# A change to a kernel

A Trainium2 kernel in Tile. Each change is traced through the code before it is run; then its result is given, and at the end why.

## The inputs

From the reference program:

~~~python
D_MODEL = 2048
BATCH = 1
SEQ = 512
DEPTH = 1
CHUNK = 64
D_RWKV = D_MODEL // 2
D_HGRN = D_MODEL - D_RWKV
RWKV_HEAD = 64
RWKV_HEADS = D_RWKV // RWKV_HEAD
DECAY_RANK = max(32, int(round(1.8 * D_RWKV ** 0.5 / 32)) * 32)
A_RANK = max(32, int(round(1.8 * D_RWKV ** 0.5 / 32)) * 32)
VRES_RANK = max(32, int(round(1.3 * D_RWKV ** 0.5 / 32)) * 32)
HGRN_EXPAND = 128
HGRN_HEADS = D_HGRN // HGRN_EXPAND
HGRN_HEAD_V = D_HGRN // HGRN_HEADS
RWKV_COLS = 4 * D_RWKV + DECAY_RANK + A_RANK
HGRN_COLS = 4 * D_HGRN
IN_COLS = RWKV_COLS + HGRN_COLS
ALPHA = (2 * DEPTH) ** 0.25
BETA = (8 * DEPTH) ** -0.25
LN_EPS = 1e-5
GN_EPS = 64e-5
RMS_EPS = 1e-5
LB_FLOOR = 1e-30
kernel_name = "rwkv7_hgrn2_parallel_deepnorm"
~~~

The reference program's inputs, by name, type and shape:

~~~text
x: float32 [1, 512, 2048]
w_in: float32 [1, 2048, 8320]
shift_mu: float32 [1, 4224]
w_decay0: float32 [1, 1024]
w_decay_up: float32 [1, 64, 1024]
a0: float32 [1, 1024]
a_up: float32 [1, 64, 1024]
k_k: float32 [1, 1024]
k_a: float32 [1, 1024]
r_k: float32 [1, 1024]
ln_x_w: float32 [1, 1024]
ln_x_b: float32 [1, 1024]
v_mix0: float32 [0, 1024]
v_mix_down: float32 [0, 1024, 32]
v_mix_up: float32 [0, 32, 1024]
lb_logits: float32 [1, 1024]
g_norm_w: float32 [1, 1024]
w_out: float32 [1, 2048, 2048]
ln_w: float32 [1, 2048]
ln_b: float32 [1, 2048]
~~~

## The kernel

This version passes the check below. Parts that the changes do not touch are left out, as marked.

~~~python
import math
import concourse.bass as bass
import concourse.tile as tile
from concourse import mybir
from concourse._compat import with_exitstack
F32 = mybir.dt.float32
F32R = mybir.dt.float32r
U8 = mybir.dt.uint8
AF = mybir.ActivationFunctionType
ALU = mybir.AluOpType
AX = mybir.AxisListType
PSUM = bass.MemoryType.PSUM
P = 128
T = 512
D = 2048
KT = D // P
DR = 1024
NPAIR = 8
NHEAD = 8
C = 64
NCH = T // C
LEVELS = (1, 2, 4, 8, 16)
DECAY = math.exp(-0.5)
ALPHA = 2.0 ** 0.25
LN_EPS = 1e-5
GN_EPS = 64e-5
RMS_EPS = 1e-5
HALF = 1024
PC_MU, PC_W0, PC_A0, PC_KK, PC_KA, PC_RK, PC_GW, PC_GB, PC_LB, PC_HW, NPC = (
    0, 33, 41, 49, 57, 65, 73, 81, 89, 97, 105)
def _order():
    o = [("w", 0)]
    for g in range(NPAIR // 2):
        for p in (2 * g, 2 * g + 1):
            o += [("k", p), ("r", p), ("v", p)]
            if g:
                o.append(("z", p - 2))
        o += [("q", 2 * g), ("f", 2 * g), ("q", 2 * g + 1), ("f", 2 * g + 1)]
        if g % 2 == 0:
            o.append(("i", g // 2))
        o += [("g", 2 * g), ("g", 2 * g + 1)]
    return o + [("z", NPAIR - 2), ("z", NPAIR - 1)]
SETS = {AF.Sigmoid: ("sigmoid",), AF.Tanh: ("exp", "sigmoid"), AF.Exp: ("exp",)}
class Plan:
    AFTER = {"pe": 0.2, "act": 0.145, "dve": 0.13, "pool": 0.06, "dma": 0.0, None: 0.1}
    TO_PE = 0.12
    LEAD = -0.35
    SLACK = 0.6
    EARLY = 0.5
    def __init__(self, room):
        self.clock = {"pe": 0.0, "dve": 0.0, "act": 0.0, "pool": 0.0, "dma": 0.0}
        self.table = None
        self.narrow = False
        self.queues = []
        self.ready, self.busy, self.banks = {}, {}, set()
        self.room = room
        self.slots = {tag: [(0, 0.0)] * n for tag, n in room.items()}
        self.count, self.used = 0, {}
    def start(self, e, op):
        t = 0.0
        for r in op.reads:
            t = max(t, self.seen(r, e))
            if r in self.banks:
                t = max(t, self.done(r, e))
        for w in op.writes:
            t = max(t, self.done(w, e))
        return t
    def done(self, name, e):
        x, by = self.busy.get(name, (0.0, e))
        return (0.0 if e == "pe" else x) if by == e else x + self.AFTER[by]
    def seen(self, name, e):
        x, by = self.ready.get(name, (-1.0, None))
        if by == e == "pe":
            return x
        return x + self.AFTER[by] + (self.TO_PE if e == "pe" else 0.0)
    def turn(self, narrow):
        return 0.0 if narrow == self.narrow else 0.1 if narrow else 0.25
    def best(self, op):
        c = []
        for e, cost, f in op.ways:
            if op.table and self.table not in op.table:
                cost += 1.3
            r = self.start(e, op)
            s = max(r, self.clock[e]) + (self.turn(op.narrow) if e == "pe" else 0.0)
            c.append((s + cost, s, r, e, f))
        return min(c, key=lambda x: x[0])
    def issue(self, op, way=None):
        end, s, r, e, f = way or self.best(op)
        f()
        if e == "pe":
            self.narrow = op.narrow
        if op.table and self.table not in op.table:
            self.table = op.table[0]
        self.clock[e] = end
# ... lines 95 to 100 left out
        for x in op.reads:
            if self.busy.get(x, (0.0, e))[0] <= end:
                self.busy[x] = (end, e)
    def fetched(self, tile, size):
        self.clock["dma"] = max(self.clock["dma"], self.clock["pe"]) + size * 128 / 360e3
        self.ready[tile.tensor.name] = (self.clock["dma"] + 2.0, "dma")
    def queue(self):
        self.queues.append([])
        return self.queues[-1]
    def add(self, queue, gen):
        queue.append([gen, None, False])
    def free(self, tag, n=1):
        return len(self.slots[tag]) >= n
    def step(self, th):
        now = self.clock["pe"]
        gen, item, held = th
# ... lines 117 to 136 left out
    def pump(self):
        moved = False
        for q in self.queues:
            while q and self.step(q[0]):
                moved = True
                if q[0][0] is None:
                    q.pop(0)
        return moved
    def until(self, test):
        idle = 0
        while not test():
            if self.pump():
                idle = 0
            else:
                self.clock["pe"] += 0.05
                idle += 1
                if idle > 4000:
                    raise RuntimeError("no thread can go on")
    def run(self, gen):
        for item in gen:
            if callable(item):
                self.until(item)
            else:
                self.issue(item)
class Op:
    def __init__(self, ways, reads, writes, table=None, narrow=False):
        def key(ap):
            return getattr(ap, "tensor", ap).name
        self.ways, self.table, self.narrow = ways, table, narrow
        self.reads, self.writes = [key(a) for a in reads], [key(a) for a in writes]
@with_exitstack
def mixer_kernel(ctx, tc, x_t, x_r, w_all, par, up, ln_wb, consts, hmask, out):
    nc = tc.nc
    pe, sc_e, dve, pool = nc.tensor, nc.scalar, nc.vector, nc.gpsimd
    cpool = ctx.enter_context(tc.tile_pool(name="cpool", bufs=1))
    spool = ctx.enter_context(tc.tile_pool(name="spool", bufs=1))
    ppool = ctx.enter_context(tc.tile_pool(name="ppool", bufs=1, space=PSUM))
    dpool = ctx.enter_context(tc.tile_pool(name="dpool", bufs=1, space=bass.MemoryType.DRAM))
    ctx.enter_context(tc.manual_schedule())
    uid = [0]
    def nm(s):
        uid[0] += 1
        return f"{s}{uid[0]}"
    PBUFS = {"main": 4, "acc": 2, "mix": 2}
    BUFS = {"t": 20, "q4": 6, "big": 1, "inv": 2, "ia": 1, "g": 4, "wr": 2, "wh": 3, "wl": 3, "pf": 1,
            "pc": 4, "up": 1, "uph": 1, "mv": 4, "rs": 8, "z": 6, "bt": 4, "bd": 4, "rt": 2, "sm": 2, "ksq": 2, "tot": 4, "nr": 2}
    plan = Plan({**BUFS, **PBUFS})
    tags = {}
    def st(tag, shape, dt=F32):
        return spool.tile(shape, dt, tag=tag, name=nm(tag), bufs=BUFS[tag])
    def take(tag, shape=(P, T), dt=F32):
        if not plan.free(tag):
            raise RuntimeError(f"no room: {tag}")
        slot = min(plan.slots[tag])
        plan.slots[tag].remove(slot)
        if tag in PBUFS:
            t = ppool.tile(list(shape), dt, tag=tag, name=nm(tag), bufs=PBUFS[tag])
            plan.banks.add(t.tensor.name)
        else:
            t = st(tag, list(shape), dt)
        name = t.tensor.name
        plan.busy[name] = (slot[1], None)
        tags[name] = tag
        return t
    def drop(*tiles):
        for t in tiles:
            name = t.tensor.name
            plan.slots[tags.pop(name)].append((plan.used.get(name, plan.count), plan.busy[name][0]))
    def room(**need):
        return lambda: all(plan.free(tag, n) for tag, n in need.items())
    def has(S, *names):
        return lambda: all(n in S for n in names)
    def landed(*tiles):
        names = [getattr(t, "tensor", t).name for t in tiles]
        def test():
            now = plan.clock["pe"] + plan.LEAD
            if not plan.free("mix") or min(plan.slots["mix"])[1] + 0.15 > now:
                return False
            return all(n in plan.ready and plan.seen(n, "pe") <= now for n in names)
        return test
    def size(ap):
        n = 1
        for s in ap.shape[1:]:
            n *= s
        return n
    def mm(o, l, r, start=True, stop=True, **kw):
        m, n = size(l), size(r)
        narrow = m < P or l.shape[0] < P
        if r.dtype == F32R:
            cost = n / 2400 + 0.0135
        elif narrow:
            cost = 0.025 if m <= 32 else 0.09 if m <= 64 else 0.16
        else:
            cost = n / 600 + 0.005
        return Op([("pe", cost, lambda: pe.matmul(o, l, r, start=start, stop=stop, **kw))], [l, r], [o],
                  narrow=narrow)
    def tr(o, i):
        return Op([("pe", 0.11, lambda: pe.transpose(o, i, ident))], [i], [o])
    def moved(o, i):
        return 0.1 if o.shape[0] < P else 0.0
    def act_way(o, i, f, scale=1.0, bias=0.0):
        cost = 0.09 + size(o) * 0.00085 + moved(o, i) + (0.06 if isinstance(scale, bass.AP) else 0.0)
        if f == AF.Copy:
            return "act", cost, lambda: sc_e.activation(o, i, f, scale=scale)
        return "act", cost, lambda: sc_e.activation(o, i, f, scale=scale, bias=bias)
    def act(o, i, f, scale=1.0, bias=0.0):
        return Op([act_way(o, i, f, scale, bias)], [i], [o], SETS.get(f))
    def dve_op(reads, o, f, n=None, per=0.00104, base=0.07):
        return Op([("dve", base + (n or size(o)) * per, f)], reads, [o])
    def tt(o, a, b, f=ALU.mult):
        return dve_op([a, b], o, lambda: dve.tensor_tensor(o, a, b, f),
                      base=0.16 if o.shape[0] < P and size(o) == C and o.tensor.name in tags else 0.07)
    def ts(o, a, s1, s2, f1, f2=None):
        if f2 is None:
            return dve_op([a], o, lambda: dve.tensor_scalar(o, a, s1, None, f1), per=0.0008)
        return dve_op([a], o, lambda: dve.tensor_scalar(o, a, s1, s2, f1, f2), per=0.0008)
    def stt(o, a, s, b, f1, f2):
        return dve_op([a, b], o, lambda: dve.scalar_tensor_tensor(o, a, s, b, f1, f2), per=0.00113,
                      base=0.085 if o.shape[0] == P else 0.25 if size(o) == C else 0.165)
    def red(o, i):
        return dve_op([i], o, lambda: dve.tensor_reduce(o, i, AX.X, ALU.add), size(i))
    def cpred(o, m, i):
        return dve_op([i], o, lambda: dve.copy_predicated(o, m, i))
    def dtr(o, i):
        return dve_op([i], o, lambda: dve.transpose(o, i), per=0.0019)
    def dve_tt_way(o, a, b, f=ALU.mult):
        return "dve", 0.08 + size(o) * 0.00105, lambda: dve.tensor_tensor(o, a, b, f)
    def pool_tt_way(o, a, b, f=ALU.mult):
        return "pool", 0.1 + size(o) * 0.0029, lambda: pool.tensor_tensor(o, a, b, f)
    def pool_tt(o, a, b, f):
        return Op([pool_tt_way(o, a, b, f)], [a, b], [o])
    def rsqrt(o, i):
        return Op([("pool", 0.25 + size(o) * 0.19,
                    lambda: pool.tensor_tensor(o, i, mhalf[:, : size(o)], ALU.pow))], [i], [o])
    def memset(o, v):
        return Op([("pool", 0.1, lambda: pool.memset(o, v))], [], [o])
    def copy(o, i, scale=1.0):
        if scale != 1.0:
            f = lambda: dve.tensor_scalar(o, i, scale, None, ALU.mult)
        else:
            f = lambda: dve.tensor_copy(o, i)
        return Op([act_way(o, i, AF.Copy, scale), ("dve", 0.075 + size(o) * 0.00105 + moved(o, i), f)], [i], [o])
    splits = plan.queue()
    evacs = plan.queue()
    def split(hi, lo, raw):
        yield act(hi, raw, AF.Copy)
        yield tt(lo, raw, hi.bitcast(F32), ALU.subtract)
    def wide(tag):
        return spool.tile([P, T], F32R, tag=tag, name=nm(tag), bufs=KT)
    xh, xl = [wide("xh") for _ in range(KT)], [wide("xl") for _ in range(KT)]
    raws, parts = {}, {}
    nload = w_all.shape[0]
    QT = HALF // 2
    def load(j):
        if j < nload:
            raws[j] = st("wr", [P, HALF])
            nc.sync.dma_start(raws[j], w_all[j])
            plan.fetched(raws[j], 4 * HALF)
    def ready(i, tags=("wh", "wl")):
        if i < 2 * nload and i not in parts:
            parts[i] = tuple(st(t, [P, QT], F32R) for t in tags)
            def run():
                yield from split(*parts[i], raws[i // 2][:, i % 2 * QT : i % 2 * QT + QT])
                if i % 2:
                    load(i // 2 + 2)
            plan.add(splits, run())
    def three(ps, lh, ll, rh, rl, first, last):
        n = size(rh)
        for i, (l, r) in enumerate(((lh, rh), (lh, rl), (ll, rh))):
            plan.clock["pe"] += n / 2400 + 0.0135 + plan.turn(False)
            plan.narrow = False
            pe.matmul(ps, l, r, start=first and i == 0, stop=last and i == 2)
            plan.pump()
        if last:
            plan.ready[ps.tensor.name] = plan.busy[ps.tensor.name] = (plan.clock["pe"], "pe")
    def by_now(t):
        n = t.tensor.name
        return n in plan.ready and plan.seen(n, "pe") <= plan.clock["pe"] + plan.LEAD
    def part(i, width):
        ready(i)
        hi, lo = parts[i]
        plan.until(lambda: by_now(lo))
        return (hi.rearrange("p (k c) -> p k c", c=width), lo.rearrange("p (k c) -> p k c", c=width))
    def main_ps(tags=("main",)):
        def test():
            now = plan.clock["pe"]
            return [t for t in tags if plan.free(t) and min(plan.slots[t])[1] + 0.15 <= now]
        plan.until(test)
        return take(min(test(), key=lambda t: min(plan.slots[t])[1]))
    def proj(u, hook=None):
        ps = main_ps()
        for j in range(4):
            if hook:
                hook(j)
            hi, lo = part(4 * u + j, P)
            for kk in range(4):
                if kk == 1:
                    ready(4 * u + j + 1)
                if kk == 2:
                    ready(4 * u + j + 2)
                k = 4 * j + kk
                three(ps, hi[:, kk], lo[:, kk], xh[k], xl[k], k == 0, k == KT - 1)
        return ps
    def rows(q, width, lh, ll, fin, order=range(KT), hook=None, tags=("main",), early=None):
        pss = []
        per = QT // width
        for j in range(KT // per):
            if hook:
                hook(j)
            hi, lo = part(q + j, width)
            for t in range(4):
                if j == 0:
                    pss.append(main_ps(tags)[:, :width])
                if early:
                    for i in early[j][t - 1 : t]:
                        ready(q + i, ("t", "t") if i in IN_T else ("wh", "wl"))
                elif 0 < t < 3:
                    ready(q + j + t)
                sl = slice(t * P, t * P + P)
                for kk in range(per):
                    n = j * per + kk
                    k = order[n]
                    three(pss[t], lh[k][:, sl], ll[k][:, sl], hi[:, kk], lo[:, kk], n == 0, n == KT - 1)
                if j == KT // per - 1:
                    fin(t, pss[t])
    nunit = [0]
    def unit(n=1):
        u = nunit[0]
        nunit[0] += n
        return u
    cst = cpool.tile([P, 3 * P + 32], F32, tag="cst", name="cst")
# ... lines 368 to 371 left out
    reset = cpool.tile([P, T], mybir.dt.bfloat16, tag="reset", name="reset")
    ones_r = cpool.tile([P, P], F32R, tag="ones_r", name="ones_r")
    hm = cpool.tile([P, 16 * len(LEVELS)], U8, tag="hm", name="hm")
    pr = cpool.tile([P, NPC], F32, tag="pr", name="pr")
    om = cpool.tile([P, 33], F32, tag="om", name="om")
    half = cpool.tile([P, 8, 8], F32, tag="half", name="half")
    mhalf = cpool.tile([P, 8], F32, tag="mhalf", name="mhalf")
    lw = cpool.tile([P, 6, 8], F32, tag="lw", name="lw")
    olb, lbm = lw[:, 4], lw[:, 5]
    HW0, HA0, HKA, HRK, HGW, HGB, HHW, HOKA = range(8)
    def hcol(i, p):
        return half[:, i, p : p + 1]
    def pcol(base, p):
        return pr[:, base + p : base + p + 1]
    def constants():
        raw = st("ksq", [P, T])[:, : 16 * len(LEVELS)]
        for t, a in ((pr, par), (cst, consts), (raw, hmask)):
            nc.sync.dma_start(t, a)
            plan.fetched(t, 4 * size(t))
        yield ts(om, pr[:, PC_MU : PC_MU + 33], -1.0, 1.0, ALU.mult, ALU.add)
        for i, c in enumerate((PC_W0, PC_A0, PC_KA, PC_RK, PC_GW, PC_GB, PC_HW)):
            yield ts(half[:, i], pr[:, c : c + 8], 0.5, None, ALU.mult)
        yield ts(half[:, HOKA], half[:, HKA], -1.0, 1.0, ALU.mult, ALU.add)
        yield memset(mhalf, -0.5)
        yield memset(reset, 1.0)
        yield memset(reset[:, ::C], 0.0)
        yield dve_op([raw], hm, lambda: dve.tensor_copy(hm, raw))
        yield act(ones_r, ones_blk, AF.Copy)
    def lower_bounds():
        l = pr[:, PC_LB : PC_LB + 8]
        yield tt(lw[:, 0], l, l, ALU.max)
        yield tt(lw[:, 1], l, lw[:, 0], ALU.subtract)
        yield act(lw[:, 1], lw[:, 1], AF.Exp)
        yield dve_op([lw], lw, lambda: dve.reciprocal(lw[:, 2], lw[:, 1]), 8)
        yield tt(lw[:, 2], lw[:, 2], lw[:, 1])
        yield tt(lw[:, 3], lw[:, 2], lw[:, 2], ALU.subtract)
        yield ts(lw[:, 4], lw[:, 3], -1.0, 1.0, ALU.mult, ALU.add)
        yield ts(lw[:, 5], lw[:, 3], 1e-30, None, ALU.max)
    def chunks(t):
        return t.rearrange("p (c s) -> p c s", s=C)
    asking = [NPAIR + NHEAD // 2]
    def evac_room(n=1):
        return lambda: plan.free("t", n + (4 if asking[0] else 0))
    def shift(ps, col, put):
        def run():
            yield evac_room()
            t = take("t")
            yield act(t, ps, AF.Identity, scale=om[:, col : col + 1])
            yield stt(t[:, 1:], ps[:, : T - 1], pcol(PC_MU, col), t[:, 1:], ALU.mult, ALU.add)
            drop(ps)
            put(t)
        plan.add(evacs, run())
    gated = [None] * KT
    SPILL = (0, 1, 2, 3, 4, 5, 8, 9, 10, 11, 12, 13)
    spill = dpool.tile([len(SPILL), P, T], F32, tag="spill", name="spill")
    def put_gated(k, g):
        gated[k] = g
        if k in SPILL:
            def run():
                yield lambda: by_now(g)
                nc.sync.dma_start(spill[SPILL.index(k)], g)
                drop(g)
            plan.add(stores, run())
    scores = {}
    ups = []
    def next_up():
        if len(ups) < NPAIR:
            upw = take("up", [P, 2, P])
            nc.sync.dma_start(upw, up[len(ups)])
            plan.fetched(upw, 8 * P)
            ups.append(upw)
# ... lines 443 to 446 left out
        yield room(t=3, q4=2, uph=1, pf=1, rs=1, ksq=1)
# ... lines 448 to 467 left out
        yield Op([act_way(sg, sg, AF.Identity, bias=1.0),
                  ("dve", 0.08 + T * 0.0008, lambda: dve.tensor_scalar(sg, sg, 1.0, None, ALU.add))], [sg], [sg])
# ... lines 470 to 475 left out
        yield act(kx2, k, AF.Identity, scale=pcol(PC_KK, p))
        yield landed(kx2)
        pss = take("mix")
# ... lines 479 to 483 left out
        rs = take("rs", [P, 8])
# ... lines 485 to 489 left out
        yield act(sg, sg, AF.Exp, scale=DECAY / 2)
# ... lines 491 to 537 left out
        yield room(ksq=2)
# ... lines 539 to 542 left out
        yield mm(psb, ones_r, rh, stop=False)
        yield mm(psb, ones_r, rl, start=False)
# ... lines 545 to 548 left out
    def rwkv_invert(sc):
        yield room(inv=2)
# ... lines 551 to 569 left out
        yt = tmp[32:64].rearrange("p (i f) -> p i f", f=32)
        def quarters(prod):
            yield landed(sc, tmp)
            pt = take("mix")
            pq = pt.rearrange("p (i f) -> p i f", f=32)
            for j in range(8):
                for g in range(4):
                    yield mm(pq[32 * g : 32 * g + 32, j], *prod(8 * g + j))
            return pt, [pq[32 * g : 32 * g + 32, :8] for g in range(4)]
# ... lines 579 to 587 left out
    def rwkv_scan(S, half, sc):
        yield has(S, "v")
        yield room(z=3, bt=2, bd=2, rt=1)
# ... lines 591 to 594 left out
        bank = {}
        def both(c, of):
            i = half * 16 + 2 * c
            return sc[:, of, i : i + 2].rearrange("p h t -> p (h t)")
        def block(ps, h, o=0):
            return ps[hc[h], o + h * 64 : o + h * 64 + 64]
        def turn(c):
            pb = bank[c] = take("mix")
            yield tr(pb[:, :P], bk[:, c])
            if c % 2 == 0:
                yield tr(pb[:, P : 2 * P], v[:, c * C : (c + 2) * C])
        def turned(c):
            pb = bank.pop(c)
            if c % 2 == 0:
                for j in range(2):
                    yield copy(zs[(c + j) % 3][64:128], pb[64 * j : 64 * j + 64, P : 2 * P])
            yield copy(bts[c % 2], pb[:, :P])
            drop(pb)
        def from_v(c, ps, o):
            yield mm(ps[:, o : o + P], both(c, 0), zs[c % 3])
# ... lines 615 to 621 left out
        ps = take("mix")
# ... lines 623 to 684 left out
        yield room(sm=1, ksq=1)
# ... lines 686 to 698 left out
        yield room(g=1, ksq=1)
# ... lines 700 to 706 left out
        yield act(sz, z, AF.Tanh, scale=0.5)
# ... lines 708 to 717 left out
        done = []
        def run(S, half):
            yield from rwkv_scan(S, half, sc)
            done.append(half)
            if len(done) == 2:
                drop(sc)
            plan.add(finishes, rwkv_finish(S, 2 * grp + half))
        for half in range(2):
            plan.add(scans[half], run(SS[half], half))
    def tiles(t):
        return t.rearrange("p (c t) -> p c t", t=P)
    def hgrn_heads(SS, h0):
        yield lambda: all(has(S, "f", "q")() for S in SS)
        yield room(q4=2, tot=4, nr=2)
# ... lines 732 to 739 left out
        def blocks32(ps, n, k, moving):
            for b in range(16):
                c, g = b // 4, slice(b % 4 * 32, b % 4 * 32 + 32)
                yield mm(ps[g, c * n : c * n + n], k[:, b * 32 : b * 32 + 32], moving(b))
        def merge(near, m, w, scores):
            yield cpred(near.rearrange("p c (b two w) -> p c b two w", two=2, w=w)[:, :, :, 1],
                        hm[:, m * 16 : m * 16 + 16].rearrange("p (b w) -> p b w", w=w)[
                            :, None].to_broadcast([P, 4, 16 // w, w]),
                        scores.rearrange("p c (b w) -> p c b w", w=w))
        yield landed(*ks, *qqs)
        ps = take("mix")
        pss = [ps[:, 192 * i : 192 * i + 192] for i in range(2)]
# ... lines 752 to 815 left out
    def hgrn_out(S, h, q, k, dt_, dg, tot, tots):
        yield room(g=1)
# ... lines 818 to 820 left out
        ps = take("mix")
# ... lines 822 to 826 left out
        yield room(rs=1)
# ... lines 828 to 830 left out
        ps = take("mix")
# ... lines 832 to 846 left out
        rs = take("rs", [P, 8])[:, :4]
# ... lines 848 to 857 left out
        yield has(S, "g")
        yield stt(g, pn, hcol(HHW, h), S["g"], ALU.mult, ALU.mult)
        drop(S["g"], pn, o2)
        put_gated(8 + h, g)
    def silu2(ps, put):
        def run():
            yield evac_room()
            t = take("t")
            yield act(t, ps, AF.Tanh, scale=0.5)
            yield stt(t, t, 1.0, ps, ALU.add, ALU.mult)
            drop(ps)
            put(t)
        plan.add(evacs, run())
    def gates(ps, h, put):
        def run():
            yield evac_room(2)
            f, k = take("t"), take("t")
            yield act(f, ps, AF.Sigmoid)
            yield act(k, ps, AF.Sigmoid, scale=-1.0)
            drop(ps)
            yield ts(f, f, olb[:, h : h + 1], lbm[:, h : h + 1], ALU.mult, ALU.add)
            yield ts(k, k, olb[:, h : h + 1], None, ALU.mult)
            put(f, k)
        plan.add(evacs, run())
    scans = [plan.queue(), plan.queue()]
    groups, finishes, preps = plan.queue(), plan.queue(), plan.queue()
    heads, stores = plan.queue(), plan.queue()
    u0, u1 = unit(), unit()
    zero, warm = take("q4", [P, P]), take("mix", [P, P])
    WARM, T0 = 9, 4.0
    dve.memset(zero, 0.0)
    for _ in range(WARM):
        pe.matmul(warm, zero, zero)
    plan.clock["pe"] = T0
    plan.busy[warm.tensor.name] = (T0, "pe")
    drop(zero, warm)
    def first(q, tag):
        if q >= 4:
            raw = take("g")
        elif q % 2 == 0:
            raws[q // 2] = st("wr", [P, HALF])
            raw = raws[q // 2][:, :QT]
        else:
            raw = raws[q // 2][:, QT:]
        src = w_all[q // 2, :, q % 2 * QT : q % 2 * QT + QT]
        def bring(c0, c1):
            nc.sync.dma_start(raw[:, c0:c1], src[:, c0:c1])
            plan.fetched(raw, 4 * (c1 - c0))
            def run():
                if q not in parts:
                    parts[q] = tuple(st(t, [P, QT], F32R) for t in ((tag, tag) if tag else ("wh", "wl")))
                hi, lo = parts[q]
                yield from split(hi[:, c0:c1], lo[:, c0:c1], raw[:, c0:c1])
                if c1 < QT:
                    return
                if q >= 4:
                    drop(raw)
                elif q % 2:
                    load(2 * u1 + 2 + q // 2)
            return run
        return bring
    def token(k):
        raw = take("t")
        nc.sync.dma_start(raw, x_t[:, k])
        plan.fetched(raw, 4 * T)
        def run():
            yield from split(xh[k], xl[k], raw)
            drop(raw)
        return run
    plan.clock["dma"] = 0.7
    arrive = []
    def fetch(k):
        a = []
        if k % 4 == 0:
            w0, w1 = first(4 * u0 + k // 4, None), first(4 * u1 + k // 4, "q4")
        if k == 0:
            a = [w0(0, P), token(k), w1(0, P), w0(P, QT), w1(P, QT)]
        elif k % 4 == 0:
            a = [w0(0, QT), token(k), w1(0, QT)]
        else:
            a = [token(k)]
        arrive.append(a)
    for k in range(12):
        fetch(k)
    ps0, ps1 = main_ps(), main_ps()
    queued = 0
    for k in range(KT):
        while queued < min(k + 5, KT):
            for run in arrive[queued]:
                plan.add(splits, run())
            queued += 1
        if 2 <= k < 6:
            plan.until(room(t=1))
            fetch(k + 10)
        if k == 6:
            plan.add(evacs, constants())
        if k >= 13:
            ready(4 * u1 + k - 9)
        qs = (4 * u0 + k // 4, 4 * u1 + k // 4)
        plan.until(lambda: by_now(xl[k]) and all(q in parts and by_now(parts[q][1]) for q in qs))
        for ps, q in zip((ps0, ps1), qs):
            hi, lo = (a.rearrange("p (k c) -> p k c", c=P) for a in parts[q])
            three(ps, hi[:, k % 4], lo[:, k % 4], xh[k], xl[k], k == 0, k == KT - 1)
    wah, aah, wlo, alo = (cpool.tile([P, T], F32R, tag=n, name=n) for n in ("wah", "aah", "wlo", "alo"))
    W = {}
    def put_wa(t):
        def run():
            f = take("t")
            lo, hi = slice(0, 64), slice(64, 128)
            yield act(f[lo], t[lo], AF.Tanh)
            yield act(f[hi], t[lo], AF.Tanh)
            yield act(wah, f, AF.Copy)
            yield memset(wlo[hi].bitcast(F32), 0.0)
            yield memset(alo[lo].bitcast(F32), 0.0)
            yield tt(wlo[lo], f[lo], wah[lo].bitcast(F32), ALU.subtract)
            yield copy(t[lo], t[hi])
            yield act(aah, t, AF.Copy)
            yield tt(alo[hi], t[hi], aah[hi].bitcast(F32), ALU.subtract)
            drop(t, f)
            W["wa"] = True
            yield from lower_bounds()
        plan.add(evacs, run())
    shift(ps0, 32, put_wa)
    gh, gl = [None] * KT, [None] * KT
    korder = list(range(6)) + list(range(8, 14)) + [14, 6, 15, 7]
    asked, whole = [], []
    def reload(n):
        while len(asked) < min(n, KT):
            k = korder[len(asked)]
            asked.append(k)
            if k in SPILL:
                plan.until(lambda: gated[k] is not None and plan.free("t", 1))
                gated[k] = take("t")
                nc.sync.dma_start(gated[k], spill[SPILL.index(k)])
                plan.fetched(gated[k], 4 * T)
    def split_gated(n):
        while len(whole) < min(n, KT):
            k = korder[len(whole)]
            reload(len(whole) + 5)
            plan.until(lambda: gated[k] is not None)
            gh[k], gl[k] = wide("xh"), wide("xl")
            plan.run(split(gh[k], gl[k], gated[k]))
            drop(gated[k])
            whole.append(k)
    def begin_out(j):
        reload(4)
        if j:
            split_gated(j)
    col0 = {"r": 0, "k": 8, "v": 16, "z": 24}
    SS = [{} for p in range(NPAIR)]
    HS = [{} for _ in range(NHEAD)]
    for name, j in _order()[1:]:
        if name == "i":
            ia = []
            def used(ia=ia):
                ia.append(None)
                if len(ia) == 5:
                    drop(ia[0])
            def fin(t, ps, ia=ia, j=j, used=used):
                def run():
                    if t == 0:
                        yield room(ia=1)
                        ia.append(take("ia", [P, 4, T]))
                    yield copy(ia[0][:, t], ps)
                    drop(ps)
                    if t == 3:
                        for S in HS[4 * j : 4 * j + 4]:
                            S.update(i=ia[0], used=used)
                plan.add(evacs, run())
            rows(4 * unit(4), T, xh, xl, fin)
            continue
        if name == "k":
# ... lines 1030 to 1033 left out
            if j % 2 == 0:
                plan.add(heads, hgrn_heads(HS[j : j + 2], j))
        if (name, j) == ("k", 0):
            ps = ps1
        else:
            ps = proj(unit(), begin_out if (name, j) == ("z", NPAIR - 1) else None)
        if name in col0:
            shift(ps, col0[name] + j, lambda t, S=SS[j], n=name: S.__setitem__(n, t))
        elif name == "f":
            gates(ps, j, lambda f, k, S=HS[j]: S.update(f=f, k=k))
        else:
            silu2(ps, lambda t, S=HS[j], n=name: S.__setitem__(n, t))
    sums, earlies, norms = plan.queue(), plan.queue(), plan.queue()
    stats = cpool.tile([P, 4, 5, 6], F32, tag="stats", name="stats")
    ys = [[None] * 4 for _ in range(4)]
    yt = []
    lnw = []
    POOL_COLS = (768, 640, 512, 512)
    blocks = [(0, 512), (512, 512), (1024, 512), (1536, 256), (1792, 256)]
    def keyed(op, reads, writes):
        op.reads, op.writes = reads, writes
        return op
    def cuts(c0, c1):
        return [(max(c0, d * T), min(c1, d * T + T)) for d in range(4) if max(c0, d * T) < min(c1, d * T + T)]
    def y_keys(t, c0, c1):
        return [f"y{t}_{c}" for c in range(c0 // 64, c1 // 64)]
    def premultiply(t, c0, c1):
        c0 = max(c0, POOL_COLS[t])
        if c0 < c1:
            y, w = ys[t][c0 // T][:, c0 % T : (c1 - 1) % T + 1], lnw[0][:, 0, c0:c1]
            k = y_keys(t, c0, c1)
            yield keyed(Op([dve_tt_way(y, y, w), pool_tt_way(y, y, w)], [], []), k, k)
    def finish(t):
        mv, rs = take("mv", [P, 4]), take("rs", [P, 1])
        k_st, k_mv, k_v, k_n, k_r, k_m = ([f"{n}{t}"] for n in ("stat", "mean", "var", "neg", "rstd", "bias"))
        yield keyed(Op([("dve", 0.1, lambda: dve.bn_aggr(mv[:, 0:2], stats[:, t]))], [], []), k_st, k_mv + k_v)
        yield keyed(ts(mv[:, 1:2], mv[:, 1:2], LN_EPS, None, ALU.add), k_v, k_v)
        yield keyed(ts(mv[:, 2:3], mv[:, 0:1], -1.0, None, ALU.mult), k_mv, k_n)
        yield keyed(rsqrt(rs, mv[:, 1:2]), k_v, k_r)
        def columns(c0, c1):
            y = ys[t][c0 // T][:, c0 % T : (c1 - 1) % T + 1]
            return y, lnw[0][:, 0, c0:c1], lnw[0][:, 1, c0:c1], out[t * P : t * P + P, c0:c1], y_keys(t, c0, c1)
        def early():
            yield keyed(pool_tt(mv[:, 3:4], mv[:, 2:3], rs, ALU.mult), k_n + k_r, k_m)
            for c0, c1 in cuts(0, POOL_COLS[t]):
                y, w, b, o, k = columns(c0, c1)
                n = c1 - c0
                yield keyed(Op([("act", 0.28 + n * 0.00083, lambda: sc_e.activation(
                    y, y, AF.Identity, scale=rs, bias=mv[:, 3:4]))], [], []), k + k_r + k_m, k)
                yield keyed(pool_tt(y, y, w, ALU.mult), k, k)
                yield keyed(pool_tt(y, y, b, ALU.add), k, k)
                nc.sync.dma_start(o, y)
        def late():
            cols = [columns(*c) for c in cuts(POOL_COLS[t], D)]
            yield from premultiply(t, *last_cols)
            for i in range(len(cols) + 1):
                if i < len(cols):
                    y, w, b, o, k = cols[i]
                    yield keyed(stt(y, w, mv[:, 2:3], y, ALU.mult, ALU.add), k + k_n, k)
                if i:
                    y, w, b, o, k = cols[i - 1]
                    yield keyed(stt(y, y, rs, b, ALU.mult, ALU.add), k + k_r, k)
                    nc.scalar.dma_start(o, y)
        plan.add(earlies, early())
        plan.add(norms, late())
    last_cols = (blocks[4][0], D)
    def row_out(t, b, ps, xr, last=True):
        c0, n = blocks[b]
        d, o = c0 // T, c0 % T
        if o == 0:
            ys[t][d] = yt[4 * t + d]
        y = ys[t][d][:, o : o + n]
        k = y_keys(t, c0, c0 + n)
        def run():
            yield keyed(stt(y, xr[:, o : o + n], ALPHA, ps, ALU.mult, ALU.add),
                        [xr.tensor.name, ps.tensor.name], k + [y.tensor.name])
            drop(ps)
            if last:
                drop(xr)
            plan.add(sums, rest())
            if b == 4:
                plan.add(sums, finish(t))
        def rest():
            yield keyed(Op([("dve", 0.07 + n * 0.00105, lambda: dve.bn_stats(stats[:, t, b], y))], [], []),
                        k, [f"stat{t}"])
            if b < 4:
                yield from premultiply(t, c0, c0 + n)
        plan.add(evacs, run())
    def residual(t, c0, n):
        xr = take("g")
        nc.sync.dma_start(xr, x_r[t, :, c0 : c0 + n])
        plan.fetched(xr, 4 * n)
        return xr
    xrs = {}
    def fin(t, ps, b):
        c0, n = blocks[b]
        if b == 0 and t == 0:
            for i in range(8):
                y2 = take("q4" if i < 6 else "inv", [P, 2, T])
                yt.extend((y2[:, 0], y2[:, 1]))
        row_out(t, b, ps, xrs[t], n == T)
    def ahead(j, b):
        if b == 0:
            split_gated(j + 2)
            if j == 8:
                plan.until(room(big=1))
                lnw.append(take("big", [P, 2, D]))
                nc.sync.dma_start(lnw[0], ln_wb[None].to_broadcast([P, 2, D]))
                plan.fetched(lnw[0], 8 * D)
        c0, n = blocks[b]
        t = j - (KT // 2 if n == T else 0) - 3
        if 0 <= t < 4:
            plan.until(room(g=1))
            xrs[t] = residual(t, c0, T)
    IN_T = (3, 4, 8, 9, 10, 11, 12, 13)
    early = ((2, 3, 4), (5,), (6,), (7, 8), (9, 10), (11, 12), (13, 14), (15,))
    for b in range(4):
        w = blocks[b][1]
        rows(4 * unit(w // P), w, gh, gl, lambda t, ps, b=b: fin(t, ps, b), korder, lambda j, b=b: ahead(j, b),
             ("main", "acc", "mix") if b else ("main",), early if b == 3 else None)
    last = 4 * unit(2)
    for t in range(4):
        sl = slice(t * P, t * P + P)
        ps = main_ps(("main", "acc", "mix"))[:, :256]
        for n, k in enumerate(korder):
            hi, lo = part(last + n // 2, 256)
            three(ps, gh[k][:, sl], gl[k][:, sl], hi[:, n % 2], lo[:, n % 2], n == 0, n == KT - 1)
        row_out(t, 4, ps, xrs[t])
    plan.until(lambda: not any(plan.queues))
def _layout(inputs):
    import numpy as np
    f = {k: np.asarray(v) for k, v in inputs.items()}
    x = f["x"][0]
    x_t = np.ascontiguousarray(x.T.reshape(KT, P, T).transpose(1, 0, 2))
    x_r = np.ascontiguousarray(x.reshape(4, P, D))
    w, wo = f["w_in"][0], f["w_out"][0]
    hg = 4 * DR + P
    units = []
    def cols(m, c0, n, per):
        a = m[:, c0 : c0 + n].reshape(KT // per, per, P, n).transpose(0, 2, 1, 3)
        units.append(a.reshape(KT // per, P, per * n))
    first = {"w": 4 * DR, "r": 0, "k": DR, "v": 2 * DR, "z": 3 * DR,
             "q": hg, "f": hg + DR, "i": hg + 2 * DR, "g": hg + 3 * DR}
    for name, j in _order():
        n = T if name == "i" else P
        cols(w, first[name] + j * n, n, HALF // n)
    k_order = list(range(6)) + list(range(8, 14)) + [14, 6, 15, 7]
    wo = wo.reshape(KT, P, D)[k_order].reshape(D, D)
    for d in range(3):
        cols(wo, d * T, T, 2)
    for d in (1536, 1792):
        cols(wo, d, 256, 4)
    w_all = np.concatenate(units, 0)
    def ch(a):
        return a.reshape(-1, P).T
    par = np.concatenate(
        [ch(f["shift_mu"][0])]
        + [ch(f[n][0]) for n in ("w_decay0", "a0", "k_k", "k_a", "r_k", "ln_x_w", "ln_x_b",
                                 "lb_logits", "g_norm_w")], 1)
    wu, au = (f[n][0].reshape(64, NPAIR, P).transpose(1, 0, 2) for n in ("w_decay_up", "a_up"))
    up = np.stack([np.concatenate([a, a], 1) for a in (wu, au)], 2)
    ln_wb = np.stack([f["ln_w"][0], f["ln_b"][0]], 0)
    e = np.arange(P)
    ident = np.eye(P, dtype=np.float32)
    blk = e[:, None] // 64 == e[None, :] // 64
    s, t = e[:, None] % 64, e[None, :] % 64
    strict = (s < t).astype(np.float32)
    m = np.where(e[None, :] < 64, np.where(e[:, None] < 64, -strict, strict), (s <= t))
    eye32 = e[:, None] % 32 == np.arange(32)
    consts = np.concatenate([ident, blk, m, eye32], 1).astype(np.float32)
    hm = []
    for b in LEVELS:
        odd = np.arange(32).reshape(-1, 2, b)[:, 1].reshape(-1)
        hm.append((e[:, None] % 32 // b == odd[None, :] // b - 1).astype(np.float32))
    hm = np.concatenate(hm, 1)
    arrs = dict(x_t=x_t, x_r=x_r, w_all=w_all, par=par, up=up, ln_wb=ln_wb, consts=consts, hmask=hm)
    return {k: np.ascontiguousarray(v) for k, v in arrs.items()}
def kernel(**inputs):
    import numpy as np
    import concourse.bacc as bacc
    from concourse.bass_utils import run_bass_kernel_spmd
    arrays = _layout(inputs)
    nc = bacc.Bacc("TRN2", target_bir_lowering=False, num_devices=1, dynamic_dma_scratch_size=1024)
    args = [
        nc.dram_tensor(n, a.shape, mybir.dt.from_np(a.dtype), kind="ExternalInput").ap()
        for n, a in arrays.items()
    ]
    out = nc.dram_tensor("out", (T, D), F32, kind="ExternalOutput").ap()
    with tile.TileContext(nc) as tc:
        mixer_kernel(tc, *args, out)
    r = run_bass_kernel_spmd(nc, [arrays], core_ids=[0])
    return np.asarray(r.results[0]["out"]).reshape(1, T, D)
~~~

## The check

Each version is built for the chip and then run in the instruction-level simulator with its race detector on. The run must end, and the outputs must be finite and agree with the reference within bounds. A version can fail by a data race, a semaphore race, a deadlock, NaN or inf, wrong values, a read of memory that it has not written, or a refusal by the build. The simulator fills memory that was never written with NaN and refuses most reads of bytes that still belong to an earlier tile. Tile gives a tile its slot at its first write; tiles of one tag take their slots in the order in which the code first writes them, while other ready work may be reordered; a deadlock over slots is found when the kernel is built.

## Change 1, to the kernel above

~~~diff
--- before.py
+++ after.py
@@ -40,6 +40,9 @@
             o.append(("i", g // 2))
         o += [("g", 2 * g), ("g", 2 * g + 1)]
     return o + [("z", NPAIR - 2), ("z", NPAIR - 1)]
+def _last_quarters():
+    o = [(2, 0)] + [(d, n + 3 - d) for n in range(13) for d in (2, 3)]
+    return o + [(2, 14), (2, 15), (3, 13), (3, 14), (3, 15)]
 SETS = {AF.Sigmoid: ("sigmoid",), AF.Tanh: ("exp", "sigmoid"), AF.Exp: ("exp",)}
 class Plan:
     AFTER = {"pe": 0.2, "act": 0.145, "dve": 0.13, "pool": 0.06, "dma": 0.0, None: 0.1}
@@ -292,11 +295,13 @@
             raws[j] = st("wr", [P, HALF])
             nc.sync.dma_start(raws[j], w_all[j])
             plan.fetched(raws[j], 4 * HALF)
-    def ready(i, tags=("wh", "wl")):
+    whole_parts = set()
+    def ready(i, home=None):
         if i < 2 * nload and i not in parts:
-            parts[i] = tuple(st(t, [P, QT], F32R) for t in tags)
+            parts[i] = home() if home else tuple(st(t, [P, QT], F32R) for t in ("wh", "wl"))
             def run():
                 yield from split(*parts[i], raws[i // 2][:, i % 2 * QT : i % 2 * QT + QT])
+                whole_parts.add(i)
                 if i % 2:
                     load(i // 2 + 2)
             plan.add(splits, run())
@@ -315,7 +320,7 @@
     def part(i, width):
         ready(i)
         hi, lo = parts[i]
-        plan.until(lambda: by_now(lo))
+        plan.until(lambda: i in whole_parts and by_now(lo))
         return (hi.rearrange("p (k c) -> p k c", c=width), lo.rearrange("p (k c) -> p k c", c=width))
     def main_ps(tags=("main",)):
         def test():
@@ -337,7 +342,7 @@
                 k = 4 * j + kk
                 three(ps, hi[:, kk], lo[:, kk], xh[k], xl[k], k == 0, k == KT - 1)
         return ps
-    def rows(q, width, lh, ll, fin, order=range(KT), hook=None, tags=("main",), early=None):
+    def rows(q, width, lh, ll, fin, order=range(KT), hook=None, tags=("main",)):
         pss = []
         per = QT // width
         for j in range(KT // per):
@@ -347,10 +352,7 @@
             for t in range(4):
                 if j == 0:
                     pss.append(main_ps(tags)[:, :width])
-                if early:
-                    for i in early[j][t - 1 : t]:
-                        ready(q + i, ("t", "t") if i in IN_T else ("wh", "wl"))
-                elif 0 < t < 3:
+                if 0 < t < 3:
                     ready(q + j + t)
                 sl = slice(t * P, t * P + P)
                 for kk in range(per):
@@ -906,6 +908,7 @@
             def run():
                 if q not in parts:
                     parts[q] = tuple(st(t, [P, QT], F32R) for t in ((tag, tag) if tag else ("wh", "wl")))
+                    whole_parts.add(q)
                 hi, lo = parts[q]
                 yield from split(hi[:, c0:c1], lo[:, c0:c1], raw[:, c0:c1])
                 if c1 < QT:
@@ -1043,122 +1046,155 @@
             gates(ps, j, lambda f, k, S=HS[j]: S.update(f=f, k=k))
         else:
             silu2(ps, lambda t, S=HS[j], n=name: S.__setitem__(n, t))
-    sums, earlies, norms = plan.queue(), plan.queue(), plan.queue()
-    stats = cpool.tile([P, 4, 5, 6], F32, tag="stats", name="stats")
+    sums, norms = plan.queue(), plan.queue()
+    stats = cpool.tile([P, 4, 4, 6], F32, tag="stats", name="stats")
     ys = [[None] * 4 for _ in range(4)]
     yt = []
     lnw = []
-    POOL_COLS = (768, 640, 512, 512)
-    blocks = [(0, 512), (512, 512), (1024, 512), (1536, 256), (1792, 256)]
     def keyed(op, reads, writes):
         op.reads, op.writes = reads, writes
         return op
-    def cuts(c0, c1):
-        return [(max(c0, d * T), min(c1, d * T + T)) for d in range(4) if max(c0, d * T) < min(c1, d * T + T)]
     def y_keys(t, c0, c1):
         return [f"y{t}_{c}" for c in range(c0 // 64, c1 // 64)]
-    def premultiply(t, c0, c1):
-        c0 = max(c0, POOL_COLS[t])
-        if c0 < c1:
-            y, w = ys[t][c0 // T][:, c0 % T : (c1 - 1) % T + 1], lnw[0][:, 0, c0:c1]
-            k = y_keys(t, c0, c1)
-            yield keyed(Op([dve_tt_way(y, y, w), pool_tt_way(y, y, w)], [], []), k, k)
+    def premultiply(t, d):
+        if t == 3 and d < AHEAD:
+            k = y_keys(t, d * T, d * T + T)
+            yield keyed(tt(ys[t][d], ys[t][d], lnw[0][:, 0, d * T : d * T + T]), k, k)
+    AHEAD = 2
     def finish(t):
         mv, rs = take("mv", [P, 4]), take("rs", [P, 1])
         k_st, k_mv, k_v, k_n, k_r, k_m = ([f"{n}{t}"] for n in ("stat", "mean", "var", "neg", "rstd", "bias"))
-        yield keyed(Op([("dve", 0.1, lambda: dve.bn_aggr(mv[:, 0:2], stats[:, t]))], [], []), k_st, k_mv + k_v)
-        yield keyed(ts(mv[:, 1:2], mv[:, 1:2], LN_EPS, None, ALU.add), k_v, k_v)
-        yield keyed(ts(mv[:, 2:3], mv[:, 0:1], -1.0, None, ALU.mult), k_mv, k_n)
+        def columns(d):
+            c0, c1 = d * T, d * T + T
+            return (ys[t][d], lnw[0][:, 0, c0:c1], lnw[0][:, 1, c0:c1], out[t * P : t * P + P, c0:c1],
+                    y_keys(t, c0, c1))
+        def small(op, reads, writes):
+            op.ways = [("dve", 0.07, op.ways[0][2])]
+            return keyed(op, reads, writes)
+        yield keyed(Op([("dve", 0.29, lambda: dve.bn_aggr(mv[:, 0:2], stats[:, t]))], [], []), k_st, k_mv + k_v)
+        yield small(ts(mv[:, 1:2], mv[:, 1:2], LN_EPS, None, ALU.add), k_v, k_v)
         yield keyed(rsqrt(rs, mv[:, 1:2]), k_v, k_r)
-        def columns(c0, c1):
-            y = ys[t][c0 // T][:, c0 % T : (c1 - 1) % T + 1]
-            return y, lnw[0][:, 0, c0:c1], lnw[0][:, 1, c0:c1], out[t * P : t * P + P, c0:c1], y_keys(t, c0, c1)
-        def early():
-            yield keyed(pool_tt(mv[:, 3:4], mv[:, 2:3], rs, ALU.mult), k_n + k_r, k_m)
-            for c0, c1 in cuts(0, POOL_COLS[t]):
-                y, w, b, o, k = columns(c0, c1)
-                n = c1 - c0
-                yield keyed(Op([("act", 0.28 + n * 0.00083, lambda: sc_e.activation(
-                    y, y, AF.Identity, scale=rs, bias=mv[:, 3:4]))], [], []), k + k_r + k_m, k)
-                yield keyed(pool_tt(y, y, w, ALU.mult), k, k)
-                yield keyed(pool_tt(y, y, b, ALU.add), k, k)
-                nc.sync.dma_start(o, y)
-        def late():
-            cols = [columns(*c) for c in cuts(POOL_COLS[t], D)]
-            yield from premultiply(t, *last_cols)
-            for i in range(len(cols) + 1):
-                if i < len(cols):
-                    y, w, b, o, k = cols[i]
-                    yield keyed(stt(y, w, mv[:, 2:3], y, ALU.mult, ALU.add), k + k_n, k)
-                if i:
-                    y, w, b, o, k = cols[i - 1]
-                    yield keyed(stt(y, y, rs, b, ALU.mult, ALU.add), k + k_r, k)
-                    nc.scalar.dma_start(o, y)
-        plan.add(earlies, early())
-        plan.add(norms, late())
-    last_cols = (blocks[4][0], D)
-    def row_out(t, b, ps, xr, last=True):
-        c0, n = blocks[b]
-        d, o = c0 // T, c0 % T
-        if o == 0:
-            ys[t][d] = yt[4 * t + d]
-        y = ys[t][d][:, o : o + n]
-        k = y_keys(t, c0, c0 + n)
+        first = [d for d in range(4) if t == 3 and d < AHEAD]
+        rest = [d for d in range(4) if d not in first]
+        if first:
+            yield small(ts(mv[:, 2:3], mv[:, 0:1], -1.0, None, ALU.mult), k_mv, k_n)
+        def less_mean(d):
+            y, w, b, o, k = columns(d)
+            return keyed(stt(y, w, mv[:, 2:3], y, ALU.mult, ALU.add), k + k_n, k)
+        def weighted(d):
+            y, w, b, o, k = columns(d)
+            return keyed(tt(y, y, w), k, k)
+        def last(d):
+            y, w, b, o, k = columns(d)
+            if d in first:
+                yield keyed(stt(y, y, rs, b, ALU.mult, ALU.add), k + k_r, k)
+            else:
+                yield keyed(tt(y, y, b, ALU.add), k, k)
+            nc.sync.dma_start(o, y)
+        def norm():
+            for d in first:
+                yield less_mean(d)
+            ahead = []
+            for d in first + rest:
+                if d in rest:
+                    yield lambda: f"scaled{t}_{d}" in done
+                    yield weighted(d)
+                ahead.append(d)
+                if len(ahead) > 1:
+                    yield from last(ahead.pop(0))
+            yield from last(ahead.pop(0))
+        plan.add(norms, norm())
+        yield small(stt(mv[:, 3:4], mv[:, 0:1], -1.0, rs, ALU.mult, ALU.mult), k_mv + k_r, k_m)
+        for d in rest:
+            y, w, b, o, k = columns(d)
+            yield keyed(Op([("act", 0.6, lambda y=y: sc_e.activation(
+                y, y, AF.Identity, scale=rs, bias=mv[:, 3:4]))], [], []), k + k_r + k_m, k)
+            done.add(f"scaled{t}_{d}")
+    done = set()
+    def row_out(t, d, ps):
+        y = ys[t][d] = yt[4 * t + d]
+        xr = xrs[t]
+        k = y_keys(t, d * T, d * T + T)
         def run():
-            yield keyed(stt(y, xr[:, o : o + n], ALPHA, ps, ALU.mult, ALU.add),
-                        [xr.tensor.name, ps.tensor.name], k + [y.tensor.name])
-            drop(ps)
-            if last:
-                drop(xr)
+            yield keyed(stt(y, xr, ALPHA, ps, ALU.mult, ALU.add), [xr.tensor.name, ps.tensor.name], k + [y.tensor.name])
+            drop(ps, xr)
             plan.add(sums, rest())
-            if b == 4:
-                plan.add(sums, finish(t))
         def rest():
-            yield keyed(Op([("dve", 0.07 + n * 0.00105, lambda: dve.bn_stats(stats[:, t, b], y))], [], []),
+            yield keyed(Op([("dve", 0.07 + T * 0.00105, lambda: dve.bn_stats(stats[:, t, d], y))], [], []),
                         k, [f"stat{t}"])
-            if b < 4:
-                yield from premultiply(t, c0, c0 + n)
+            if d == 3:
+                yield from finish(t)
+            else:
+                yield from premultiply(t, d)
         plan.add(evacs, run())
-    def residual(t, c0, n):
-        xr = take("g")
-        nc.sync.dma_start(xr, x_r[t, :, c0 : c0 + n])
-        plan.fetched(xr, 4 * n)
-        return xr
     xrs = {}
-    def fin(t, ps, b):
-        c0, n = blocks[b]
-        if b == 0 and t == 0:
+    def residual(t, d):
+        plan.until(room(g=1))
+        xrs[t] = take("g")
+        nc.sync.dma_start(xrs[t], x_r[t, :, d * T : d * T + T])
+        plan.fetched(xrs[t], 4 * T)
+    def fin(t, ps, d):
+        if d == 0 and t == 0:
             for i in range(8):
                 y2 = take("q4" if i < 6 else "inv", [P, 2, T])
                 yt.extend((y2[:, 0], y2[:, 1]))
-        row_out(t, b, ps, xrs[t], n == T)
-    def ahead(j, b):
-        if b == 0:
+        row_out(t, d, ps)
+    def ahead(j, d):
+        if d == 0:
             split_gated(j + 2)
             if j == 8:
                 plan.until(room(big=1))
                 lnw.append(take("big", [P, 2, D]))
                 nc.sync.dma_start(lnw[0], ln_wb[None].to_broadcast([P, 2, D]))
                 plan.fetched(lnw[0], 8 * D)
-        c0, n = blocks[b]
-        t = j - (KT // 2 if n == T else 0) - 3
-        if 0 <= t < 4:
-            plan.until(room(g=1))
-            xrs[t] = residual(t, c0, T)
-    IN_T = (3, 4, 8, 9, 10, 11, 12, 13)
-    early = ((2, 3, 4), (5,), (6,), (7, 8), (9, 10), (11, 12), (13, 14), (15,))
-    for b in range(4):
-        w = blocks[b][1]
-        rows(4 * unit(w // P), w, gh, gl, lambda t, ps, b=b: fin(t, ps, b), korder, lambda j, b=b: ahead(j, b),
-             ("main", "acc", "mix") if b else ("main",), early if b == 3 else None)
-    last = 4 * unit(2)
+        if 0 <= j - KT // 2 - 3 < 4:
+            residual(j - KT // 2 - 3, d)
+    banks = ("main", "acc", "mix")
+    for d in range(2):
+        rows(4 * unit(4), T, gh, gl, lambda t, ps, d=d: fin(t, ps, d), korder, lambda j, d=d: ahead(j, d),
+             banks if d else banks[:1])
+    q0 = 4 * unit(8)
+    seq = _last_quarters()
+    homes = {}
+    def home(n):
+        if n < 10:
+            return lambda: tuple(take("t", (P, QT), F32R) for _ in range(2))
+        if n == 10:
+            return lambda: tuple(take("ksq", (P, QT), F32R) for _ in range(2))
+        if n < 13:
+            def both():
+                if not homes:
+                    homes["ia"] = take("ia", (P, 4, QT), F32R)
+                return homes["ia"][:, 2 * (n - 11)], homes["ia"][:, 2 * (n - 11) + 1]
+            return both
+    def quarters(upto):
+        for i in range(min(upto, len(seq))):
+            d, n = seq[i]
+            ready(q0 + i, home(n) if d == 3 else None)
+    pss = []
+    for j in range(KT):
+        ahead(j, 2)
+        hi, lo = part(q0 + seq.index((2, j)), T)
+        for t in range(4):
+            if j == 0:
+                pss.append(main_ps(banks))
+            if 0 < t < 3:
+                quarters(seq.index((2, j + t)) + 1 if j + t < KT else seq.index((3, j + t - 3)) + 1)
+            sl = slice(t * P, t * P + P)
+            three(pss[t], gh[korder[j]][:, sl], gl[korder[j]][:, sl], hi, lo, j == 0, j == KT - 1)
+            if j == KT - 1:
+                fin(t, pss[t], 2)
     for t in range(4):
         sl = slice(t * P, t * P + P)
-        ps = main_ps(("main", "acc", "mix"))[:, :256]
+        ps = main_ps(banks)
         for n, k in enumerate(korder):
-            hi, lo = part(last + n // 2, 256)
-            three(ps, gh[k][:, sl], gl[k][:, sl], hi[:, n % 2], lo[:, n % 2], n == 0, n == KT - 1)
-        row_out(t, 4, ps, xrs[t])
+            if t == 0 and n == 1:
+                quarters(len(seq))
+            if n == 4:
+                residual(t, 3)
+            hi, lo = part(q0 + seq.index((3, n)), T)
+            three(ps, gh[k][:, sl], gl[k][:, sl], hi, lo, n == 0, n == KT - 1)
+        row_out(t, 3, ps)
     plan.until(lambda: not any(plan.queues))
 def _layout(inputs):
     import numpy as np
@@ -1179,10 +1215,10 @@
         cols(w, first[name] + j * n, n, HALF // n)
     k_order = list(range(6)) + list(range(8, 14)) + [14, 6, 15, 7]
     wo = wo.reshape(KT, P, D)[k_order].reshape(D, D)
-    for d in range(3):
+    for d in range(2):
         cols(wo, d * T, T, 2)
-    for d in (1536, 1792):
-        cols(wo, d, 256, 4)
+    last = [wo[n * P : n * P + P, d * T : d * T + T] for d, n in _last_quarters()]
+    units.append(np.stack([np.concatenate(last[i : i + 2], 1) for i in range(0, len(last), 2)]))
     w_all = np.concatenate(units, 0)
     def ch(a):
         return a.reshape(-1, P).T
~~~

### Trace

1. Hunks in order.
- `_last_quarters` is new and gives 32 `(d, n)` pairs.
- `ready` takes `home` instead of `tags`, and a set `whole_parts` is added.
- `part` also waits on `i in whole_parts`, `rows` loses `early`, and `first` adds `q` to the set.
- The tail is rewritten: `stats` becomes [P,4,4,6], `earlies` goes, and `finish`, `row_out`, `residual` and `fin` change.
- Blocks 2 and 3 are streamed from interleaved quarters. Their parts live in `wh`/`wl`, `t` (20 slots), `ksq` (2) and `ia` (1).
- `_layout` packs the last 16 loads in the new order.

2. Index arithmetic. `_last_quarters` starts with (2,0). For n = 0..12 it adds (2,n+1),(3,n), which runs (2,1),(3,0),(2,2),(3,1) … (2,13),(3,12). Then come (2,14),(2,15),(3,13),(3,14),(3,15). That is 1+26+5 = 32 pairs, each block having 0..15 once. Units are 4+4+8 = 16, against 4·3+2+2 = 16 before, so `nload` is unchanged. `q0 = 4 * unit(8)` covers 32 quarters.

3. Host layout. `np.concatenate(last[i : i + 2], 1)` gives [128,1024], and 16 of them are stacked. This matches the [8,128,1024] pieces of `cols`. Load i//2, half i%2 is then `seq[i]`. Rows are permuted by `k_order`, and the kernel pairs quarter (d,n) with `gh[korder[n]]`, so the products match.

4. Does the hand-over from block 1 use the right homes? In `rows` at j=15, `ready(q+16)` and `ready(q+17)` use the default home for q0 and q0+1. Those are (2,0) and (2,1), which are `wh`/`wl` in the new plan too. At j=0, t=2, `quarters(seq.index((2,2))+1)` covers four entries: (3,0) goes to `t`, (2,2) to `wh`.

5. Do the three `wh`/`wl` slots hold out, given that the split for a tile may be emitted before later matmuls?
- At j the live tiles are j, j+1, j+2. The third takes the slot of j−1, whose matmuls have all been emitted.
- At j=14, t=1 gives (2,15). At t=2, j+t=16 gives (3,13), on the slot of (2,13), which is finished.
- At j=15, t=1 adds nothing. At t=2, 17−3 = 14 gives (3,14), on the slot of (2,14), whose readers are emitted.
- (3,15) comes at `if t == 0 and n == 1`, on the slot of (2,15), after all of block 2.
- No split waits on a matmul that sits behind it, so no slot cycle appears.

6. The other homes. Quarters (3,0)..(3,9) take 20 `t` tiles, which is every slot, and `take` raises if one is missing.
- Printed users of `t` give it back: `token` drops `raw`, `put_wa` drops `t, f`, and `split_gated` drops each reloaded tile by j=14 of block 0 through `split_gated(j + 2)`.
- Drops of the `S` entries lie partly in left-out lines. All 16 gated tiles must exist before block 0 ends.
- `ksq` needs two at n=10. `ia` needs one, freed by `if len(ia) == 5: drop(ia[0])` once four heads have called `used` (the calls are left out).
- The `ia` tile is [P,4,512] of 4 bytes, the size already used, so no space grows.

7. The shared `ia` tile: could part n=12 be read before it is written, since `by_now` goes by tensor name and n=11 sets that name? Slices are 0,1 and then 2,3. The name alone would pass early, but `plan.until(lambda: i in whole_parts and by_now(lo))` requires the split generator to have passed its last yield. At that same point the old code already called `load`. `step` is partly left out, but the add stands behind both yields of `split`. Parts made in `first` are added at creation, yet they are awaited at their own loop with `by_now` and are not read through `part`.

8. `wr` loads. `splits` is filled in rising i, since `quarters` iterates from 0 and `ready` skips known parts. Each odd i issues `load(i // 2 + 2)` after its own splits, so two `wr` slots suffice, and `raws[i // 2]` exists when its run begins.

9. Operand shapes. `part(..., T)` returns [P,1,512] and the new loops pass `hi`, `lo` without `[:, kk]`, while the output is [P,512]. Is that legal? The element counts are equal: 512 moving columns into one 2 KiB bank, which the Trainium skill's PSUM page allows. A size-1 dimension changes no addresses. Whether the builder compares ranks is not stated, so this stays a small doubt.

10. PSUM. Block 2 holds four banks while block 1's four are evacuated, 8 in all. Block 3 takes one per t. `start` is only at k index 0 and every group has its own bank, so the skill's warning about two open groups in one bank does not bite.

11. Residuals. `row_out` binds `xr = xrs[t]` before block 3 overwrites `xrs[t]` at n==4. The wait `plan.until(room(g=1))` pumps `evacs`, which drop `g` after `stt`. Block 2's banks are complete by then, so the wait can end.

12. Statistics. Four `bn_stats` of 512 fill `stats[:, t, 0..3]`. `sums` is one queue, so d=3's stats and `finish(t)` follow d=0..2 of that t. `bn_aggr` reads four written groups. `mv[:,0:2]` is written there, `mv[:,3:4]` by the `stt` (mean·−1·rs), and `mv[:,2:3]` only for t=3, the only reader being `less_mean`.

13. Values. For t<3 and the rest of t=3: ACT gives y·rs − mean·rs, then DVE does ·w and +b. For t=3, d=0,1: `premultiply` follows `bn_stats`, then y·w − mean·w, then ·rs + b. Both equal the layer norm. `lnw` is fetched at j=8 of block 0, long before.

14. Order in `norm`: `weighted(d)` must be emitted after the activation. `done.add(...)` follows that yield and `yield lambda: f"scaled{t}_{d}" in done` waits for it. `sums` does not wait on `norms`, so no circle. The trailing `last(ahead.pop(0))` stores the fourth block; each store follows its add.

15. Names. `done`, `first`, `last` and `rest` are local where they shadow; `rwkv_group` sets its own `done` and `rwkv_invert` its own `quarters`. `AHEAD` is set before any call, and removed `POOL_COLS`, `IN_T`, `blocks` have no printed user left.

16. Weighing. No fault was found. The riskiest new access is the `ia` part for n=12, closed by `i in whole_parts`. Remaining doubts are all 20 `t` slots being free and the [P,1,512] moving operand. The forecast is that the version passes.

Verdict before the run: it passes the check (chance of passing: 83 in 100).

### Result

The version passed the check. It also gave the right result on a Trainium2 chip.

## Why change 1 passed

A near version deadlocked:

~~~text
DeadlockException: Deadlock detected!
Tile wh1750_10406 (needed by I-10409, InstActivation from kernel.py::243) is waiting for a slot of tag 'wh' of pool 'spool' (bufs=3); all of that tag's slots are held by wh1670_10036, wh1745_10372, wh1747_10390.
If the tiles on a line above must be live at the same time, raise bufs= for their tag or give some of them another tag.
  line 1258, in kernel: with tile.TileContext(nc) as tc:
~~~

From that version to this one:

~~~diff
--- before.py
+++ after.py
@@ -42,6 +42,6 @@
     return o + [("z", NPAIR - 2), ("z", NPAIR - 1)]
 def _last_quarters():
-    o = [(d, n) for n in range(13) for d in (2, 3)]
-    return o + [(2, 13), (2, 14), (2, 15), (3, 13), (3, 14), (3, 15)]
+    o = [(2, 0)] + [(d, n + 3 - d) for n in range(13) for d in (2, 3)]
+    return o + [(2, 14), (2, 15), (3, 13), (3, 14), (3, 15)]
 SETS = {AF.Sigmoid: ("sigmoid",), AF.Tanh: ("exp", "sigmoid"), AF.Exp: ("exp",)}
 class Plan:
~~~

The easiest place to break is the three slots of `wh`. While block 1 runs, `rows` calls `ready(q + j + t)` with no home, so its last two trips put entries 0 and 1 of `seq` into `wh`/`wl` (j=14, t=2 and j=15, t=2). The line `o = [(2, 0)] + [(d, n + 3 - d) for n in range(13) for d in (2, 3)]` makes those (2,0) and (2,1), both finished in block 2. Then (3,0) goes to `t`, and only (3,13), (3,14), (3,15) need `wh` in block 3: three tiles, three slots.

In the near version `seq` begins (2,0), (3,0), so (3,0) took a `wh` slot. Every `t` row of block 3 reads all sixteen quarters, so none of (3,0), (3,13), (3,14), (3,15) can be released before the last row, and four tiles contend for three slots.

The message fits: `wh1670_10036` is far older than `wh1745_10372` and `wh1747_10390`, and `wh1750_10406` waits. Reading them as (3,0), (3,13), (3,14) and (3,15) is likely; the message does not say. The three slots come from `"wh": 3` in `BUFS`, which the message repeats as `bufs=3`; that a tile keeps its slot until its last reader is how the message's "must be live at the same time" is read here.

The trace in hindsight. The forecast was right. Step 4 decided it, with "Those are (2,0) and (2,1), which are `wh`/`wl` in the new plan too"; step 5 finished the slot count for the last three quarters.

Two steps are false in a detail. Step 4 has j=15 make both q0 and q0+1, but q0 is already made at j=14, t=2, where j + t is 16, so `ready(q+16)` does nothing at j=15; the homes are the same. Step 5: "At j=14, t=1 gives (2,15)". That tile is already made at j=13, t=2, where j + t is 15, so `ready` skips it. Its slot is that of (2,12), and the conclusion stands.

Step 6 rested on left-out lines for the drops of the `t`, `ksq` and `ia` tiles; the pass settles that they are free in time. Step 9's doubt about the [P,1,512] moving operand is settled too: it builds, and the result on the chip is right.

To carry over. When a streamed order is interleaved and some entries get another home, check which entries an older prefetch reaches first with the default tag, and count the tiles of that tag that must live to the end of the last pass against its `bufs`.
